# A change to a kernel

A Trainium2 kernel in Tile for eight cores. Each change is traced through the code before it is run; then its result is given, and at the end why.

## The inputs

From the reference program:

~~~python
D_MODEL = 1024
BATCH = 1
SEQ = 512
DEPTH = 2
DEC_BATCH = 1
DEC_SEQ = 1024
PAST_LEN = 128
N_MIXERS = 2
N_A_LAYERS = (DEPTH + 1) // 2
N_B_LAYERS = DEPTH // 2
A_HEADS = 8
A_Q_LORA = 384
A_KV_LORA = 256
A_NOPE = 128
A_ROPE = 64
A_V = 128
A_WIDTH = A_HEADS * A_V
A_IN = A_Q_LORA + A_KV_LORA + A_ROPE + A_WIDTH
ROPE_THETA = 10000.0
Q_BLOCK = 128
B_WIDTH = 2 * D_MODEL
B_GROUPS = 8
B_GROUP_DIM = B_WIDTH // B_GROUPS
B_CHUNK = 128
B_IN = 3 * B_WIDTH
RMS_EPS = 1e-6
LN_EPS = 1e-5
kernel_name = "hybrid_mla_gmlp_encoder"
_first_inputs = setup_float32
_narrow_inputs = setup_float32
~~~

The reference program's inputs, by name, type and shape, before any split over the cores:

~~~text
x_prompt: bfloat16 [1, 512, 1024]
x_sample: bfloat16 [1, 1024, 1024]
norm_g: bfloat16 [2, 1024]
final_g: bfloat16 [1024]
a_w_in: bfloat16 [1, 1024, 1728]
a_q_norm: bfloat16 [1, 384]
a_kv_norm: bfloat16 [1, 256]
a_w_q_up: bfloat16 [1, 384, 1536]
a_w_kv_up: bfloat16 [1, 256, 2048]
a_w_out: bfloat16 [1, 1024, 1024]
b_w_in: bfloat16 [1, 1024, 6144]
b_ln_g: bfloat16 [1, 2048]
b_ln_b: bfloat16 [1, 2048]
b_w_s: bfloat16 [1, 8, 128, 128]
b_b_s: bfloat16 [1, 8, 128]
b_w_out: bfloat16 [1, 2048, 1024]
~~~

## The kernel

This version passes the check below. Parts that the changes do not touch are left out, as marked.

~~~python
import contextlib
import ml_dtypes
import numpy as np
import concourse.bass as bass
import concourse.tile as tile
from concourse import mybir
from concourse.libnrt import (
    TRN2_NUM_CORES_PER_NODE,
    PhysicalAddress,
    get_dma_mask_from_physical,
    logical_to_physical_core_id,
)
G8 = [list(range(8))]
F32 = mybir.dt.float32
BF = mybir.dt.bfloat16
HF = mybir.dt.float16
AF = mybir.ActivationFunctionType
OP = mybir.AluOpType
AX = mybir.AxisListType
D = 1024
SCALE = float((128 + 64) ** -0.5)
def input_shard_spec():
    c = ("core_a", "core_b", "hbm")
    return {
        "x_prompt": (None, c, None),
        "x_sample": (None, c, None),
        "a_w_q_up": (None, None, c),
        "a_w_kv_up": (None, None, c),
    }
def _tables():
    inv = 10000.0 ** (-np.arange(0, 64, 2, dtype=np.float32) / 64)
    ang = np.arange(1024, dtype=np.float32)[:, None] * inv[None, :].astype(np.float32)
    ang = np.concatenate([ang, ang], axis=-1)
    cos, sin = np.cos(ang).astype(np.float32), np.sin(ang).astype(np.float32)
    qtab = np.concatenate([cos.T, sin.T], axis=0)
    sgn = np.concatenate([-sin[:, :32], sin[:, 32:]], axis=1)
    ktab = np.concatenate([cos, sgn], axis=1)
    return np.ascontiguousarray(qtab), np.ascontiguousarray(ktab)
def kernel(tc, ins, outs):
    nc = tc.nc
    qtab_np, ktab_np = _tables()
    qtab_d = nc.inline_tensor((qtab_np * SCALE).astype(np.float16), name="qtab_const")
# ... lines 43 to 46 left out
    quad_d = nc.inline_tensor(np.tile(np.eye(32, dtype=np.float32), (4, 4)), name="quad_const")
    pair_d = nc.inline_tensor(np.tile(np.eye(64, dtype=np.float32), (2, 2)), name="pair_const")
    es = contextlib.ExitStack()
    with es, tc.manual_schedule():
# ... lines 51 to 54 left out
        pss = es.enter_context(tc.psum_pool(name="pss", bufs=2))
        flip = [0]
        def big():
            return psb.tile([128, 1024], F32, name="psbig", tag="big")
        def small(shape=(128, 512), dt=F32, tag=None):
            if tag is None:
                flip[0] ^= 1
                tag = "sa" if flip[0] else "sb"
            return pss.tile(list(shape), dt, name="ps" + tag, tag=tag)
        ev_s = cst.tile([128, 2, 8, 3, 128], HF, name="ev_s")
        ev_p = cst.tile([128, 8, 6, 64], HF, name="ev_p")
        oall_s = cst.tile([128, 8, 128], HF, name="oall_s")
        oall_p = cst.tile([128, 8, 64], HF, name="oall_p")
        vp_all = cst.tile([128, 8, 128], BF, name="vp_all")
        svp_all = cst.tile([128, 8, 2, 64], BF, name="svp_all")
        fin1 = cst.tile([128, 2, 8, 256], BF, name="fin1")
        fin2 = cst.tile([128, 8, 512], BF, name="fin2")
# ... lines 72 to 74 left out
        ones_h = cst.tile([128, 128], HF, name="ones_h")
        nc.vector.memset(ones_h[:], 1.0)
        wz = cst.tile([128, 512], HF, name="wz")
        nc.vector.memset(wz[:], 0.0)
        mhalf = cst.tile([128, 4], F32, name="mhalf")
        nc.vector.memset(mhalf[:], -0.5)
        invn = cst.tile([128, 1], F32, name="invn")
        nc.vector.memset(invn[0:64, :], 1.0 / 384)
        nc.vector.memset(invn[64:128, :], 1.0 / 256)
        eps = cst.tile([128, 1], F32, name="eps")
        nc.vector.memset(eps[:], 1e-6)
        warm = big()
        def warm_up(n):
            for i in range(n):
                nc.tensor.matmul(warm[:, 0:512], lhsT=ones_h[:], rhs=wz[:], start=True, stop=True)
        warm_up(9)
        X = cst.tile([128, 3, 512], BF, name="X")
# ... lines 92 to 95 left out
        pairm = cst.tile([128, 128], F32, name="pairm")
        nc.scalar.dma_start(out=pairm[:], in_=pair_d[:, :])
        sq0 = sml.tile([128, 1], F32, name="sq0", tag="gl", bufs=1)
        nc.scalar.activation(sq0[:], eps[:, 0:1], AF.Sqrt)
        aes = contextlib.ExitStack()
        apool = aes.enter_context(tc.sbuf_pool(name="apool", bufs=1))
        W = {}
        w_in = ins["a_w_in"][0].rearrange("(k p) c -> p k c", p=128)
        w_outA = ins["a_w_out"][0].rearrange("(k p) c -> p k c", p=128)
        w_inB = ins["b_w_in"][0].rearrange("(k p) c -> p k c", p=128)
        w_outB = ins["b_w_out"][0].rearrange("(k p) c -> p k c", p=128)
        srcs = []
        for j in range(2):
            srcs.append((("wl", j), w_in[:, 4 * j:4 * j + 4, 0:704], 4, 704))
        for j in range(2):
            srcs.append((("ga", j), w_in[:, :, 704 + 512 * j:704 + 512 * (j + 1)], 8, 512))
        for j in range(2):
            srcs.append((("oa", j), w_outA[:, 4 * j:4 * (j + 1), :], 4, 1024))
        for nm, off in (("v", 2048), ("u", 0), ("g", 4096)):
            for j in range(4):
# ... lines 116 to 119 left out
        def prefetch(n=1, after=None):
            for _ in range(n):
                s = next(it, None)
                if s is None:
                    return
                key, src, a, b = s
                t = ring.tile([128, 4096], BF, name="w_%s%d" % key, tag="ring")
                tv = t[:, 0:a * b].rearrange("p (a b) -> p a b", a=a)
                d = nc.sync.dma_start(out=tv, in_=src)
                if after is not None:
                    tc.add_manual_dep(d.ins, after.ins.name, mybir.DependencyInfo(mybir.DependencyClass.Sync, mybir.DependencyReason.DATA))
                W[key] = tv
        def cload(eng, name, shape, dt, src, pool=cst):
            t = pool.tile(list(shape), dt, name=name)
            eng.dma_start(out=t[:], in_=src)
            return t
        identb = cload(nc.gpsimd, "identb", [128, 128], BF, identb_d[:, :])
        gr1 = cload(nc.gpsimd, "gr1", [16, 128], BF, ins["norm_g"].rearrange("l (k p) -> (l k) p", p=128))
        prefetch(1)
        ident = cload(nc.gpsimd, "ident", [128, 128], HF, ident_d[:, :])
        for h in range(2):
            nc.sync.dma_start(out=X[h * 64:(h + 1) * 64, 2, :], in_=x_p[:, h * 512:(h + 1) * 512])
        prefetch(1)
        pid = nc.gpsimd.partition_id()
        ktab_s = cload(nc.gpsimd, "ktab_s", [128, 128], F32, ktab_s_d[bass.ds(pid, 1), :, :].rearrange("o p c -> (o p) c"))
        ktab_p = cst.tile([128, 128], F32, name="ktab_p")
        nc.gpsimd.dma_start(out=ktab_p[64:128, :], in_=ktab_p_d[bass.ds(pid, 1), :, :].rearrange("o p c -> (o p) c"))
        gr2 = cst.tile([64, 128], BF, name="gr2")
        lng, lnb = ins["b_ln_g"][0], ins["b_ln_b"][0]
        nc.sync.dma_start(out=gr2[0:3, :], in_=ins["a_q_norm"][0].rearrange("(k p) -> k p", p=128))
        nc.sync.dma_start(out=gr2[3:5, :], in_=ins["a_kv_norm"][0].rearrange("(k p) -> k p", p=128))
        nc.sync.dma_start(out=gr2[5:21, :], in_=lng.rearrange("(k p) -> k p", p=128))
        nc.sync.dma_start(out=gr2[21:37, :], in_=lnb.rearrange("(k p) -> k p", p=128))
        gd = lng.rearrange("(g d p) -> g d p", d=2, p=128)
        nc.gpsimd.dma_start(out=gr2[37:39, :], in_=gd[bass.ds(pid, 1)].rearrange("o d p -> (o d) p"))
        gd = lnb.rearrange("(g d p) -> g d p", d=2, p=128)
        nc.gpsimd.dma_start(out=gr2[39:41, :], in_=gd[bass.ds(pid, 1)].rearrange("o d p -> (o d) p"))
        wkv = cload(nc.sync, "wkv", [128, 2, 256], BF, ins["a_w_kv_up"][0].rearrange("(k p) c -> p k c", p=128), apool)
        wq = cload(nc.sync, "wq", [128, 3, 192], BF, ins["a_w_q_up"][0].rearrange("(k p) c -> p k c", p=128), apool)
        prefetch(1)
        qtab = apool.tile([128, 1024], HF, name="qtab")
        def junk():
            return sml.tile([128, 512], BF, name="junk", tag="junk", bufs=2)
        def rstd_of(ss_ap, out_p, inv, eps, name):
            n = out_p.shape[-1]
            t = sml.tile([128, 4], F32, name=name + "_ms", tag="ms")
            nc.vector.tensor_scalar(t[:, 0:n], ss_ap, inv, eps, op0=OP.mult, op1=OP.add)
            nc.gpsimd.tensor_tensor(out_p, t[:, 0:n], mhalf[:, 0:n], op=OP.pow)
        def sq(src, acc, on_act):
            if on_act:
                nc.scalar.activation(junk()[:], src, AF.Square, accum_out=acc)
            else:
                nc.vector.scalar_tensor_tensor(junk()[:], src, 1.0, src, op0=OP.mult, op1=OP.mult, accum_out=acc)
        def root(src, out_s, out_r, scale, bias):
            nc.scalar.activation(out_s, src, AF.Sqrt, scale=scale, bias=bias)
            nc.vector.reciprocal(out_r, out_s)
        def scale_0(i, src, r, on_act=False):
            h0 = sml.tile([128, 512], HF, name="h0", tag="h0", bufs=3)
            if on_act:
                nc.scalar.activation(h0[:], src, AF.Copy, scale=r)
            else:
                nc.vector.tensor_scalar(h0[:], src, r, None, op0=OP.mult)
            return h0
        def scale_1(i, h0, g8, hT, tag=None):
            pT = small((128, 1024), HF, tag=tag)
            for j in range(4):
                nc.tensor.transpose(pT[:, j * 128:(j + 1) * 128], h0[:, j * 128:(j + 1) * 128], ident[:])
            nc.vector.tensor_tensor(
                hT[:, :, i * 64:(i + 1) * 64].rearrange("c (h j) t -> c h j t", h=2),
                pT[:, 0:512].rearrange("c (j h t) -> c h j t", j=4, h=2),
                g8.rearrange("c (h j) -> c h j", h=2).unsqueeze(3).to_broadcast([128, 2, 4, 64]), op=OP.mult)
# ... lines 191 to 194 left out
        ) as cc:
            s_ak, s_aq, s_ap, s_os, s_op, s_vp, s_svp, *s_fin = cc.sems
            hT = sml.tile([128, 8, 192], HF, name="hT", tag="hT", bufs=1)
            ssA = sml.tile([128, 3], F32, name="ssA", tag="ssq")
            X1 = cst.tile([128, 8, 192], F32, name="X1")
            sqB = cst.tile([128, 8, 192], BF, name="sqB")
            hR = sqB[:].bitcast(HF)[:, :, 0:128]
            gm1 = cst.tile([128, 16], F32, name="gm1")
            rsA = sml.tile([128, 6], F32, name="rsA", tag="rsA", bufs=1)
            epsx = sml.tile([128, 2], F32, name="epsx", tag="epsx", bufs=1)
# ... lines 205 to 218 left out
            nc.tensor.matmul(ptA[:, 0:2], lhsT=pairm[:], rhs=ssA[:, 0:2], start=True, stop=True)
            root(ptA[:, 0:2], rsA[:, 0:2], rsA[:, 2:4], 1.0 / D, eps[:, 0:1])
            for i in range(2):
                p0 = slice(i * 64, (i + 1) * 64)
                nc.vector.tensor_scalar(epsx[p0, 0:1], ptA[p0, i:i + 1], 1e-6 / D, 1e-12, op0=OP.mult, op1=OP.add)
                nc.vector.tensor_copy(epsx[p0, 1:2], rsA[p0, 2 + i:3 + i])
            warm_up(6)
            hs = [scale_0(0, X[:, 0], rsA[:, 2:3]), scale_0(1, X[:, 1], rsA[:, 3:4], True), None]
            def wl(k, a, b):
                return W[("wl", k // 4)][:, k % 4, a:b]
            K1, K2 = big(), big()
            ps_kv, ps_q = K1[:, 0:512], K2[:, 0:512]
            def lat_kv(ks):
                for k in ks:
                    nc.tensor.matmul(ps_kv[:, 0:320], lhsT=hR[:, k, :], rhs=wl(k, 384, 704), start=k == 0, stop=k == 7)
            def lat_q(ks):
                for k in ks:
                    nc.tensor.matmul(ps_q[:, 0:384], lhsT=hR[:, k, :], rhs=wl(k, 0, 384), start=k == 0, stop=k == 7)
            sq(X[:, 2], ssA[:, 2:3], True)
            lat_kv(range(4))
            lat_q(range(4))
            ptP = small(tag="sb")
            nc.tensor.matmul(ptP[:, 0:1], lhsT=pairm[:], rhs=ssA[:, 2:3], start=True, stop=True)
            scale_1(0, hs[0], gm1[:, 0:8], hT, "sa")
            scale_1(1, hs[1], gm1[:, 0:8], hT, "sa")
            nc.scalar.activation(rsA[:, 4:5], ptP[:, 0:1], AF.Sqrt, scale=1.0 / D, bias=eps[:, 0:1])
            lat_kv(range(4, 8))
            lat_q(range(4, 8))
            def lat_pm(ks):
                for k in ks:
                    f, l = k == 0, k == 7
                    nc.tensor.matmul(ps_p[0:64, 0:384], lhsT=hT[:, k, 128:192], rhs=wl(k, 0, 384), start=f, stop=l)
                    nc.tensor.matmul(ps_p[64:128, 0:320], lhsT=hT[:, k, 128:192], rhs=wl(k, 384, 704), start=f, stop=l)
            send_s = apool.tile([128, 6, 128], HF, name="send_s")
            send_p = apool.tile([128, 6, 64], HF, name="send_p")
            lat_s = apool.tile([128, 768], HF, name="lat_s")
            lat_p = apool.tile([128, 384], HF, name="lat_p")
            ss = sml.tile([128, 3], F32, name="lss", tag="lss")
            lrs = sml.tile([128, 3], F32, name="lrs", tag="lrs")
            def rope_k(psrc, tab, dst, lo, hi, nm):
                t1 = sml.tile([128, 64], F32, name=nm + "t1", tag="rk1", bufs=2)
                t2 = sml.tile([128, 64], F32, name=nm + "t2", tag="rk2", bufs=2)
                nc.vector.tensor_tensor(t1[lo:hi, :], psrc, tab[lo:hi, 0:64], op=OP.mult)
                nc.vector.tensor_tensor(t2[lo:hi, 0:32], psrc[:, 32:64], tab[lo:hi, 64:96], op=OP.mult)
                nc.vector.tensor_tensor(t2[lo:hi, 32:64], psrc[:, 0:32], tab[lo:hi, 96:128], op=OP.mult)
                nc.vector.tensor_tensor(dst.rearrange("p (a c) -> p a c", a=2), t1[lo:hi, :].unsqueeze(1).to_broadcast([hi - lo, 2, 64]),
                                        t2[lo:hi, :].unsqueeze(1).to_broadcast([hi - lo, 2, 64]), op=OP.add)
            sgA = apool.tile([128, 8, 192], BF, name="sgA")
            gps = {}
            def gate_mm(f):
                if f % 2 == 0:
                    gps[f // 2] = small(tag="sa")
                ps, wt = gps[f // 2], W[("ga", f // 4)]
                a = f % 2
                for k in range(8):
                    nc.tensor.matmul(ps[:, a * 192:(a + 1) * 192], lhsT=wt[:, k, (f % 4) * 128:(f % 4 + 1) * 128],
                                     rhs=hT[:, k, :], start=k == 0, stop=k == 7)
            def gate_act(f2):
                th = sml.tile([128, 384], F32, name="thA", tag="th", bufs=2)
                nc.scalar.activation(th[:], gps[f2][:, 0:384], AF.Tanh, scale=0.5)
                gps[f2] = (gps[f2], th)
            def gate_dve(f2):
                ps, th = gps[f2]
                nc.vector.scalar_tensor_tensor(sgA[:, f2 * 2:f2 * 2 + 2, :].rearrange("p a t -> p (a t)"),
                                               th[:], 1.0, ps[:, 0:384], op0=OP.add, op1=OP.mult)
            def gate_ev(f2):
                gate_act(f2)
                gate_dve(f2)
            later = []
            def gate(f2):
                gate_mm(2 * f2)
                gate_mm(2 * f2 + 1)
                gate_act(f2)
                later.append(lambda: gate_dve(f2))
            ktab_r = apool.tile([128, 128], F32, name="ktab_r")
            nc.vector.tensor_scalar(ktab_r[:], ktab_s[:], epsx[:, 1:2], None, op0=OP.mult)
            nc.scalar.activation(junk()[:, 0:256], ps_kv[:, 0:256], AF.Square, accum_out=ss[:, 1:2])
            root(ss[:, 1:2], ss[:, 1:2], lrs[:, 1:2], 1.0 / 256, epsx[:, 0:1])
            nc.vector.tensor_scalar(lat_s[:, 384:640], ps_kv[:, 0:256], lrs[:, 1:2], None, op0=OP.mult)
            rope_k(ps_kv[:, 256:320], ktab_r, lat_s[:, 640:768], 0, 128, "rs")
            nc.scalar.activation(junk()[:, 0:384], ps_q[:, 0:384], AF.Square, accum_out=ss[:, 0:1])
            nc.scalar.activation(ss[:, 0:1], ss[:, 0:1], AF.Sqrt, scale=1.0 / 384, bias=epsx[:, 0:1])
            def sq_p():
                j2 = junk()
                nc.scalar.activation(j2[0:64, 0:384], ps_p[0:64, 0:384], AF.Square, accum_out=ss[0:64, 2:3])
                nc.scalar.activation(j2[64:128, 0:256], ps_p[64:128, 0:256], AF.Square, accum_out=ss[64:128, 2:3])
            def rstd_lp():
                root(ss[:, 2:3], ss[:, 2:3], lrs[:, 2:3], invn[:, 0:1], eps[:, 0:1])
            def send(q, ts, pL):
                for j, t in enumerate(ts):
                    nc.tensor.transpose(pL[:, j * 128:(j + 1) * 128], lat_s[:, t * 128:(t + 1) * 128], ident[:])
                nc.vector.tensor_copy(send_s[:, 3 * q:3 * q + 3, :], pL[:, 0:384].rearrange("c (t n) -> c t n", t=3))
                sem = (s_ak, s_aq)[q]
                i_as = cc.remote_dma_broadcast_einops(
                    ev_s[:, q].rearrange("p r t n -> p r (t n)"), send_s[:, 3 * q:3 * q + 3, :].rearrange("p t n -> p (t n)"), remote_sem=sem, repeat="R p f -> S p R f")
                cc.wait_inc(sem, i_as, acquire=[ev_s[:, q]])
            pg = small((128, 1024), BF, tag="sa")
            nc.tensor.transpose(pg[:, 0:41], gr2[0:41, :], identb[0:41, 0:41])
            nc.vector.reciprocal(rsA[:, 5:6], rsA[:, 4:5])
            hs[2] = scale_0(2, X[:, 2], rsA[:, 5:6])
            send(0, (3, 4, 5), small((128, 1024), HF, tag="sb"))
            dq = nc.sync.dma_start(out=qtab[:], in_=qtab_d[:, :])
            tc.add_manual_dep(dq.ins, cc.last_trigger.ins.name, mybir.DependencyInfo(mybir.DependencyClass.Sync, mybir.DependencyReason.DATA))
            nc.vector.reciprocal(lrs[:, 0:1], ss[:, 0:1])
            nc.vector.tensor_scalar(lat_s[:, 0:384], ps_q[:, 0:384], lrs[:, 0:1], None, op0=OP.mult)
            gm2 = cst.tile([128, 41], F32, name="gm2")
            nc.vector.tensor_copy(gm2[:], pg[:, 0:41])
            wqh = apool.tile([128, 3, 256], HF, name="wqh")
            wkvh = apool.tile([128, 2, 256], HF, name="wkvh")
            for k in range(2):
                nc.scalar.activation(wkvh[:, k, :], wkv[:, k, :], AF.Copy, scale=gm2[:, 3 + k:4 + k])
            for k in range(3):
                nc.scalar.activation(wqh[:, k, 0:192], wq[:, k, :], AF.Copy, scale=gm2[:, k:k + 1])
            scale_1(2, hs[2], gm1[:, 0:8], hT, "sa")
            send(1, (0, 1, 2), small((128, 1024), HF, tag="sb"))
            nc.vector.tensor_scalar(wqh[:, :, 192:224], wqh[:, :, 160:192], -1.0, None, op0=OP.mult)
            nc.vector.tensor_copy(wqh[:, :, 224:256], wqh[:, :, 128:160])
            ps_p = big()[:, 0:512]
            lat_pm(range(8))
            sq_p()
            gate_mm(0)
            rstd_lp()
            rope_k(ps_p[64:128, 256:320], ktab_p, lat_p[64:128, 256:384], 64, 128, "rp")
            gate_mm(1)
            nc.vector.tensor_scalar(lat_p[:, 0:256], ps_p[:, 0:256], lrs[:, 2:3], None, op0=OP.mult)
            nc.vector.tensor_scalar(lat_p[0:64, 256:384], ps_p[0:64, 256:384], lrs[0:64, 2:3], None, op0=OP.mult)
            QT = apool.tile([128, 1536], HF, name="QT")
            QR = apool.tile([128, 1536], HF, name="QR")
            KT = apool.tile([128, 1536], HF, name="KT")
            V = apool.tile([128, 12, 128], HF, name="V")
            def lat(t, c):
                if c < 2:
                    return ev_s[:, int(t < 3), 4 * c:4 * c + 4, t % 3, :]
                return ev_p[:, :, t, :]
            def r3(ap, c):
                return ap.rearrange("p (r n) -> p r n", r=4 if c < 2 else 8)
            def proj_k(c, tag="sa", dve=False):
                ck = small(tag=tag)
                for k in range(2):
                    nc.tensor.matmul(r3(ck[:], c), lhsT=wkvh[:, k, 0:128], rhs=lat(3 + k, c), start=k == 0, stop=k == 1)
                (nc.vector.tensor_copy if dve else nc.scalar.copy)(KT[:, c * 512:(c + 1) * 512], ck[:])
            def proj_q(c, tag="sa"):
                cq = small(tag=tag)
                for k in range(3):
                    nc.tensor.matmul(r3(cq[:], c), lhsT=wqh[:, k, 0:128], rhs=lat(k, c), start=k == 0, stop=k == 2)
                nc.scalar.activation(QT[:, c * 512:(c + 1) * 512], cq[:], AF.Copy, scale=SCALE)
            def proj_r(c, tag="sa"):
                cr = small(tag=tag)
                for k in range(3):
                    nc.tensor.matmul(r3(cr[:], c), lhsT=wqh[:, k, 128:256], rhs=lat(k, c), start=k == 0, stop=k == 2)
                tb = qtab[:, 512:1024] if c == 1 else qtab[:, 0:512]
                nc.vector.tensor_tensor(QR[:, c * 512:(c + 1) * 512], cr[:], tb, op=OP.mult)
            def proj_v(c, tag="sa", act=False):
                cv = small(tag=tag)
                for i in range(4):
                    for k in range(2):
                        if c < 2:
                            nc.tensor.matmul(cv[:, i * 128:(i + 1) * 128], lhsT=ev_s[:, 0, 4 * c + i, k, :], rhs=wkvh[:, k, 128:256], start=k == 0, stop=k == 1)
                        else:
                            for a in range(2):
                                nc.tensor.matmul(cv[a * 64:(a + 1) * 64, i * 128:(i + 1) * 128], lhsT=ev_p[:, 2 * i + a, 3 + k, :], rhs=wkvh[:, k, 128:256],
                                                 start=k == 0, stop=k == 1)
                (nc.scalar.copy if act else nc.vector.tensor_copy)(V[:, c * 4:(c + 1) * 4, :], cv[:].rearrange("p (i d) -> p i d", i=4))
            osend_s = apool.tile([128, 8, 128], HF, name="osend_s")
            osend_p = apool.tile([128, 8, 64], HF, name="osend_p")
            st8 = {}
            NU = 10
            def subs(u):
                if u < 8:
                    return [(u * 128, 0, 0, 8)]
                return [(1024 + ((u - 8) * 2 + i) * 128, 512 * i, 8, 4) for i in range(2)]
            def att_S(u):
                S = big()
                for q0, off, v0, nk in subs(u):
                    for i, c in enumerate((0, 1) if u < 8 else (2,)):
                        o = S[:, off + i * 512:off + (i + 1) * 512]
                        nc.tensor.matmul(o, lhsT=QT[:, q0:q0 + 128], rhs=KT[:, c * 512:(c + 1) * 512], start=True, stop=False)
                        nc.tensor.matmul(r3(o, c), lhsT=QR[:, q0:q0 + 128], rhs=lat(5, c), start=False, stop=True)
                n = len(subs(u))
                nm = sml.tile([128, 2], F32, name="nm", tag="nm")
                nc.vector.reduce_max(nm[:, 0:n], S[:].rearrange("p (a c) -> p a c", a=n), axis=AX.X, negate=True)
                Pt = apool.tile([128, 1024], HF, name="Pt", tag="Pt", bufs=3)
                l = sml.tile([128, 2], F32, name="l", tag="l")
                w = 1024 // n
                for i in range(n):
                    nc.scalar.activation(Pt[:, i * w:(i + 1) * w], S[:, i * w:(i + 1) * w], AF.Exp, bias=nm[:, i:i + 1], accum_out=l[:, i:i + 1])
                st8[u] = (Pt, l)
            def att_T(u):
                Pt, l = st8[u]
                n = len(subs(u))
                r = sml.tile([128, 2], F32, name="r", tag="r")
                nc.vector.reciprocal(r[:, 0:n], l[:, 0:n])
                dgs = []
                for i in range(n):
                    dg = sml.tile([128, 128], HF, name="dg", tag="dg", bufs=5)
                    nc.gpsimd.tensor_scalar(dg[:], ident[:], r[:, i:i + 1], 0.5, op0=OP.mult, op1=OP.mult)
                    dgs.append(dg)
                PT = apool.tile([128, 1024], HF, name="PT", tag="PT", bufs=3)
                tp = small((128, 1024), HF, tag="sa")
                for kt in range(8):
                    nc.tensor.transpose(tp[:, kt * 128:(kt + 1) * 128], Pt[:, kt * 128:(kt + 1) * 128], ident[:])
                nc.vector.tensor_copy(PT[:], tp[:])
                st8[u] = (PT, dgs)
            blk = {"n": 0, "dg": []}
            def att_rb(u):
                _, dgs = st8[u]
                blk["dg"] += dgs
                if len(blk["dg"]) == 4:
                    rb = small(tag="sb")
                    for i in range(4):
                        nc.tensor.matmul(rb[:, i * 128:(i + 1) * 128], lhsT=ones_h[:], rhs=blk["dg"][i][:], start=True, stop=True)
                    rbs = sml.tile([128, 512], F32, name="rbs", tag="rbs", bufs=1)
                    nc.scalar.copy(rbs[:], rb[:])
                    blk["rbs"] = rbs
                    blk["dg"] = []
            def att_PV(u):
                PT, dgs = st8[u]
                for q0, off, v0, nk in subs(u):
                    j = blk["n"] % 4
                    if j == 0:
                        blk["po"] = small(tag="sb")
                    po = blk["po"]
                    for kt in range(nk):
                        nc.tensor.matmul(po[:, j * 128:(j + 1) * 128], lhsT=V[:, v0 + kt, :], rhs=PT[:, off + kt * 128:off + (kt + 1) * 128], start=kt == 0, stop=kt == nk - 1)
                    if j == 3:
                        later.append(lambda c=blk["n"] // 4, po=po, rbs=blk["rbs"]: evac(c, po, rbs))
                    blk["n"] += 1
            def evac(c, po, rbs):
                if c < 2:
                    dst = osend_s[:, 4 * c:4 * c + 4, :].rearrange("p s n -> p (s n)")
                else:
                    dst = osend_p[:].rearrange("p s n -> p (s n)")
                nc.vector.tensor_tensor(dst, po[:], rbs[:], op=OP.mult)
                if c == 1:
                    i_os = cc.remote_dma_broadcast_einops(oall_s[:], osend_s[:], remote_sem=s_os, rearrange="R p S f -> S p R f")
                    cc.wait_inc(s_os, i_os, acquire=[oall_s[:]])
            def flush():
                for fn in later:
                    fn()
                later.clear()
            ogT = apool.tile([128, 8, 192], HF, name="ogT")
            proj_k(0, "sa")
            proj_k(1, "sb", True)
            pL2 = small((128, 1024), HF, tag="sb")
            for j in range(3):
                nc.tensor.transpose(pL2[:, j * 128:(j + 1) * 128], lat_p[:, j * 128:(j + 1) * 128], ident[:])
            nc.vector.tensor_copy(send_p[:].rearrange("c (h j) t -> c h j t", h=2), pL2[:, 0:384].rearrange("c (j h t) -> c h j t", j=3, h=2))
            i_ap = cc.remote_dma_broadcast_einops(
                ev_p[:].rearrange("p r t n -> p r (t n)"), send_p[:].rearrange("p t n -> p (t n)"), remote_sem=s_ap, repeat="R p f -> S p R f")
            t_ap = cc.last_trigger
            cc.wait_inc(s_ap, i_ap, acquire=[ev_p[:]])
            prefetch(1, t_ap)
            ws = cload(nc.sync, "ws", [128, 8, 128], BF, ins["b_w_s"][0].rearrange("g p q -> p g q"), apool)
# ... lines 472 to 476 left out
            fgt = cst.tile([128, 512], BF, name="fgt")
            for h in range(2):
                nc.sync.dma_start(out=fgt[h * 64:(h + 1) * 64, :], in_=ins["final_g"][h * 512:(h + 1) * 512].partition_broadcast(64))
            fgq = cst.tile([128, 256], BF, name="fgq")
# ... lines 481 to 483 left out
            wsT = cst.tile([128, 8, 128], BF, name="wsT")
            wsr = cst.tile([128, 2, 128], BF, name="wsr")
            bsh = cst.tile([128, 8, 128], BF, name="bsh")
            bsho = cst.tile([128, 128], F32, name="bsho")
            bias_s = cst.tile([128, 16, 128], HF, name="bias_s")
            bias_o = cst.tile([128, 2, 128], F32, name="bias_o")
            wdup = cst.tile([128, 2, 2, 64], BF, name="wdup")
# ... lines 491 to 493 left out
            nc.gpsimd.tensor_scalar(bsh[:], bs_raw[:], 0.5, 1.0, op0=OP.mult, op1=OP.mult)
            def prep_1(_):
                pW = small((128, 1024), BF, tag="sb")
                for g in range(8):
                    nc.tensor.transpose(pW[:, g * 128:(g + 1) * 128], ws[:, g, :], identb[:])
                nc.scalar.activation(wsT[:].rearrange("p g q -> p (g q)"), pW[:], AF.Copy, scale=0.5)
            def prep_2(_):
                pW2 = small((128, 1024), BF, tag="sb")
                for qh in range(2):
                    nc.tensor.transpose(pW2[:, qh * 128:(qh + 1) * 128], wdup[:, qh].rearrange("p d c -> p (d c)"), identb[:])
                nc.scalar.activation(wsr[:].rearrange("p a b -> p (a b)"), pW2[:, 0:256], AF.Copy, scale=0.5)
            fill = {0: [(prep_1, 0)], 1: [(prep_2, 0), (proj_k, 2)], 2: [(gate, 2)], 3: [(proj_q, 2)], 4: [(proj_r, 2)],
                    5: [(lambda c: proj_v(c, act=True), 2)]}
            proj_v(0, "sa", True)
            proj_v(1, "sb")
            nc.scalar.activation(sq0[:], eps[:, 0:1], AF.Tanh)
            gate_act(0)
            proj_r(0, "sb")
            proj_q(0, "sa")
            gate_dve(0)
            proj_r(1, "sb")
            att_S(0)
            proj_q(1, "sa")
            att_S(1)
            gate(1)
# ... lines 519 to 527 left out
            def res(a):
                pp[a] = big()[:, 0:512] if a < 2 else small(tag="sb")[:]
                for h in ((a,) if a < 2 else (0, 1)):
                    for c in range(4):
                        for i in ((0, 1) if a < 2 else (2,)):
                            o = c * 128 + i * 64 if a < 2 else (h * 4 + c) * 64
                            nc.tensor.matmul(pp[a][:, o:o + 64], lhsT=X[:, i, c * 128:(c + 1) * 128], rhs=identb[:, h * 64:(h + 1) * 64], start=o == 0, stop=False)
# ... lines 535 to 550 left out
            i_op = cc.remote_dma_broadcast_einops(oall_p[:], osend_p[:], remote_sem=s_op, rearrange="R p S f -> S p R f")
            cc.wait_inc(s_op, i_op, acquire=[oall_p[:]])
            prefetch(2)
            gl = sml.tile([128, 1], F32, name="gl", tag="gl", bufs=1)
            nc.scalar.activation(gl[:], eps[:, 0:1], AF.Sqrt)
            hT2 = cst.tile([128, 8, 192], HF, name="hT2")
            rbc = cst.tile([128, 192], F32, name="rbc")
            TK = {0: (0, 128), 1: (128, 192)}
# ... lines 559 to 561 left out
                def mm(f, k):
                    o = (f % 4) * 128 if a < 2 else f * 64
                    nc.tensor.matmul(pp[a][:, o:o + n], lhsT=W[("oa", k // 4)][:, k % 4, f * 128:(f + 1) * 128], rhs=ogT[:, k, t0:t0 + n],
                                     start=False, stop=k == 7 and f % (last + 1) == last)
# ... lines 566 to 573 left out
            def statB(p):
                t0, t1 = TK[p]
                for f in range(8):
                    nc.tensor.matmul(B4[:, t0:t1], lhsT=ones_h[:], rhs=sqB[:, f, t0:t1], start=f == 0, stop=f == 7)
                nc.scalar.activation(rbc[:, t0:t1], B4[:, t0:t1], AF.Sqrt, scale=1.0 / D, bias=eps[:, 0:1])
                nc.vector.reciprocal(rbc[:, t0:t1], rbc[:, t0:t1])
                for f in range(8):
                    nc.vector.scalar_tensor_tensor(hT2[:, f, t0:t1], X1[:, f, t0:t1], gm1[:, 8 + f:9 + f], rbc[:, t0:t1], op0=OP.mult, op1=OP.mult)
# ... lines 582 to 603 left out
            vs = bpool.tile([128, 2048], BF, name="vs")
            vp = bpool.tile([128, 8, 128], BF, name="vp")
            uT = bpool.tile([128, 16, 192], BF, name="uT")
            svT = bpool.tile([128, 16, 128], BF, name="svT")
            svp_send = bpool.tile([128, 2, 8, 64], BF, name="svp_send")
            sT = bpool.tile([128, 16, 192], BF, name="sT")
            X1b = bpool.tile([128, 8, 192], BF, name="X1b")
            nc.gpsimd.tensor_copy(X1b[:], X1[:])
            def v_s(j, ps=None, mid=None):
                wt = W[("v", j)]
                ps = small() if ps is None else ps
                for k in range(8):
                    if k == 4 and mid is not None:
                        mid()
                    nc.tensor.matmul(ps[:, 0:512], lhsT=hT2[:, k, 0:128], rhs=wt[:, k, :], start=k == 0, stop=k == 7)
                if j == 0:
                    nc.scalar.activation(gl[:], eps[:, 0:1], AF.Gelu)
                nc.scalar.activation(vs[:, j * 512:(j + 1) * 512], ps[:, 0:512], AF.Gelu)
            def v_p(j):
                wv = W[("v", j)].rearrange("p k (s h d) -> p k s h d", s=2, h=2)
                ps = small()
                for k in range(8):
                    for h in range(2):
                        nc.tensor.matmul(ps[h * 64:(h + 1) * 64, 0:256].rearrange("p (s d) -> p s d", s=2), lhsT=hT2[:, k, 128:192], rhs=wv[:, k, :, h, :],
                                         start=k == 0, stop=k == 7)
                nc.scalar.activation(vp[:, 2 * j:2 * j + 2, :].rearrange("p s d -> p (s d)"), ps[:, 0:256], AF.Gelu)
# ... lines 630 to 642 left out
            stp = sml.tile([128, 2, 6], F32, name="stp", tag="stp")
            for j in range(2):
                nc.vector.bn_stats(stp[:, j, :], vp[:, 4 * j:4 * j + 4, :].rearrange("p s d -> p (s d)"))
            mvp = sml.tile([128, 2], F32, name="mvp", tag="mvp")
            nc.vector.bn_aggr(mvp[:], stp[:])
            m2 = sml.tile([128, 1], F32, name="m2", tag="m2")
            nc.vector.tensor_tensor(m2[:], mvp[:, 0:1], mvp[:, 0:1], op=OP.mult)
            nc.vector.tensor_tensor(mvp[:, 1:2], mvp[:, 1:2], m2[:], op=OP.add)
            rv = sml.tile([128, 2], F32, name="rv", tag="rv")
            def send_vp():
                pm = small()
                nc.tensor.matmul(pm[:, 0:2], lhsT=pairm[:], rhs=mvp[:], start=True, stop=True)
                mvq = sml.tile([128, 2], F32, name="mvq", tag="mvq")
                nc.vector.tensor_scalar(mvq[:], pm[:, 0:2], 0.5, None, op0=OP.mult)
                m3 = sml.tile([128, 1], F32, name="m3", tag="m3")
# ... lines 658 to 662 left out
                i_vp = cc.remote_dma_broadcast_einops(vp_all[:], vp[:], remote_sem=s_vp, rearrange="R p S f -> S p R f")
                cc.wait_inc(s_vp, i_vp, acquire=[vp_all[:]])
                t_vp.append(cc.last_trigger)
            t_vp = []
            v_s(3, None, send_vp)
            prefetch(2, t_vp[0])
            st = sml.tile([128, 4, 6], F32, name="st", tag="st")
            for j in range(4):
                nc.vector.bn_stats(st[:, j, :], vs[:, j * 512:(j + 1) * 512])
            mv = sml.tile([128, 2], F32, name="mv", tag="mv")
# ... lines 673 to 675 left out
            def feat_tiles(key, j, cb, mid=None):
                wt = W[(key, j)]
                for a2 in range(2):
                    ps = small()
                    for a in range(2):
                        f = a2 * 2 + a
                        for k in range(8):
                            nc.tensor.matmul(ps[:, a * 192:(a + 1) * 192], lhsT=wt[:, k, f * 128:(f + 1) * 128], rhs=hT2[:, k, :],
                                             start=k == 0, stop=k == 7)
                    cb(j * 4 + a2 * 2, ps)
                    if mid is not None:
                        mid(a2)
            def u_cb(f, ps):
                nc.scalar.activation(uT[:, f:f + 2, :].rearrange("p a t -> p (a t)"), ps[:, 0:384], AF.Gelu)
            def mix_s(f4):
                pv = small()
                for a in range(4):
                    f = f4 * 4 + a
                    nc.tensor.matmul(pv[:, a * 128:(a + 1) * 128], lhsT=vs[:, f * 128:(f + 1) * 128], rhs=wsT[:, f // 2, :], start=True, stop=True)
                for a in range(4):
                    f = f4 * 4 + a
                    nc.vector.scalar_tensor_tensor(svT[:, f, :], pv[:, a * 128:(a + 1) * 128], gm2[:, 5 + f:6 + f], bias_s[:, f, :], op0=OP.mult, op1=OP.add)
            def mix_p(h):
                pv = small()
                for c in range(4):
                    for qh in range(2):
                        nc.tensor.matmul(pv[:, c * 128:(c + 1) * 128], lhsT=vp_all[h * 64:(h + 1) * 64, 2 * c + qh, :], rhs=wsr[h * 64:(h + 1) * 64, qh, :],
                                         start=qh == 0, stop=qh == 1)
                nc.vector.scalar_tensor_tensor(svp_send[:, h].rearrange("p (c a) n -> p c (a n)", c=4), pv[:].rearrange("p (c n) -> p c n", c=4),
                                               gm2[:, 37 + h:38 + h], bias_o[:, h, :].unsqueeze(1).to_broadcast([128, 4, 128]), op0=OP.mult, op1=OP.add)
# ... lines 706 to 709 left out
            i_svp = cc.remote_dma_broadcast_einops(svp_all[:], svp_send[:], remote_sem=s_svp, rearrange="R p t S f -> S p R t f")
            cc.wait_inc(s_svp, i_svp, acquire=[svp_all[:]])
            prefetch(2, cc.last_trigger)
            feat_tiles("u", 2, u_cb, lambda a2: mix_s(a2))
# ... lines 714 to 717 left out
            def g_cb(f, ps):
                th = sml.tile([128, 384], F32, name="thB", tag="th", bufs=2)
                nc.scalar.activation(th[:], ps[:, 0:384], AF.Tanh, scale=0.5)
                sg = sml.tile([128, 384], BF, name="sgB", tag="sgB", bufs=2)
                nc.vector.scalar_tensor_tensor(sg[:], th[:], 1.0, ps[:, 0:384], op0=OP.add, op1=OP.mult)
                if f == 0:
                    nc.vector.tensor_tensor(uT[:, :, 128:192], uT[:, :, 128:192], svp_all[:].rearrange("p r t n -> p (r t) n"), op=OP.mult)
                nc.vector.tensor_tensor(sT[:, f:f + 2, :].rearrange("p a t -> p (a t)"), sg[:], uT[:, f:f + 2, :].rearrange("p a t -> p (a t)"), op=OP.mult)
# ... lines 726 to 729 left out
            fss = sml.tile([128, 4], F32, name="fss", tag="fss", bufs=1)
            PC = [(128, 64, 0), (0, 64, 0), (64, 32, 2), (96, 32, 3)]
            def store(i):
                t0, nt, a = PC[i]
                with tc.If(pid_sp == 0):
                    if i == 0:
                        o = outs[0][0].rearrange("(r t) (q c) -> q t r c", t=64, q=2)
                    else:
                        o = outs[1][0].rearrange("(r a t) (q c) -> a q t r c", a=128 // nt, t=nt, q=128 // nt)[a]
                    for q in range(128 // nt):
                        nc.sync.dma_start(out=o[q], in_=fin[i][q * nt:(q + 1) * nt])
# ... lines 741 to 754 left out
            def fin_b(i, ps):
                nt = PC[i][1]
                w = nt * 8
                yg = bpool.tile([128, 512], BF, name="yg", tag="yg", bufs=2)
                rs = sml.tile([128, 3], F32, name="frs", tag="rs")
# ... lines 760 to 765 left out
                for arm in tc.SwitchCoreId([mybir.EngineType.Pool], n=4 * TRN2_NUM_CORES_PER_NODE):
                    rank = arm.logical % 8
                    base = arm.logical - rank
                    def phys(r):
                        return logical_to_physical_core_id(base + r, arm.node_id_4, trn_type="TRN2")
# ... lines 771 to 774 left out
                    else:
                        n = sum(bin(get_dma_mask_from_physical(phys(r), dst)).count("1") for r in range(1, 8))
                        cc.wait_inc(s_fin[i], n, acquire=[fin_all[i]])
            ps = None
            for i in range(4):
# ... lines 780 to 790 left out
~~~

## The check

Each version is built for the chip and then run in the instruction-level simulator with its race detector on. The run must end, and the outputs must be finite and agree with the reference within bounds. A version can fail by a data race, a semaphore race, a deadlock, NaN or inf, wrong values, a read of memory that it has not written, or a refusal by the build. The simulator fills memory that was never written with NaN and refuses most reads of bytes that still belong to an earlier tile. Tile gives a tile its slot at its first write; tiles of one tag take their slots in the order in which the code first writes them, while other ready work may be reordered; a deadlock over slots is found when the kernel is built. The race detector takes semaphore waits and drains, with what follows from them, as order. Queue order serves between TensorE's matmuls and transposes, except in the row-tile case below; on another engine it does not order a compute instruction's write after an earlier compute instruction's read, whatever the distance. It also counts as data races, when nothing orders them, two engines on one PSUM bank and 32-partition quadrant, reads included; two matmuls from different row tiles of one tiling mode into one bank and quadrant; and two Pool instructions in which different Q7 cores both read or both write the same 16 partitions, the cores being counted from each operand's start partition. A wait on an engine's compute instruction covers its earlier compute instructions. Most reads of SBUF or PSUM bytes last written under another tensor's name are refused, padding included.

## Change 1, to the kernel above

~~~diff
--- before.py
+++ after.py
@@ -105,8 +105,8 @@
         w_inB = ins["b_w_in"][0].rearrange("(k p) c -> p k c", p=128)
         w_outB = ins["b_w_out"][0].rearrange("(k p) c -> p k c", p=128)
         srcs = []
-        for j in range(2):
-            srcs.append((("wl", j), w_in[:, 4 * j:4 * j + 4, 0:704], 4, 704))
+        srcs.append((("wl", 0), w_in[:, :, 384:704], 8, 320))
+        srcs.append((("wl", 1), w_in[:, :, 0:384], 8, 384))
         for j in range(2):
             srcs.append((("ga", j), w_in[:, :, 704 + 512 * j:704 + 512 * (j + 1)], 8, 512))
         for j in range(2):
@@ -135,7 +135,7 @@
             return t
         identb = cload(nc.gpsimd, "identb", [128, 128], BF, identb_d[:, :])
         gr1 = cload(nc.gpsimd, "gr1", [16, 128], BF, ins["norm_g"].rearrange("l (k p) -> (l k) p", p=128))
-        prefetch(1)
+        prefetch(2)
         ident = cload(nc.gpsimd, "ident", [128, 128], HF, ident_d[:, :])
         for h in range(2):
             nc.sync.dma_start(out=X[h * 64:(h + 1) * 64, 2, :], in_=x_p[:, h * 512:(h + 1) * 512])
@@ -148,16 +148,18 @@
         lng, lnb = ins["b_ln_g"][0], ins["b_ln_b"][0]
         nc.sync.dma_start(out=gr2[0:3, :], in_=ins["a_q_norm"][0].rearrange("(k p) -> k p", p=128))
         nc.sync.dma_start(out=gr2[3:5, :], in_=ins["a_kv_norm"][0].rearrange("(k p) -> k p", p=128))
+        wkv = cload(nc.sync, "wkv", [128, 2, 256], BF, ins["a_w_kv_up"][0].rearrange("(k p) c -> p k c", p=128), apool)
         nc.sync.dma_start(out=gr2[5:21, :], in_=lng.rearrange("(k p) -> k p", p=128))
         nc.sync.dma_start(out=gr2[21:37, :], in_=lnb.rearrange("(k p) -> k p", p=128))
         gd = lng.rearrange("(g d p) -> g d p", d=2, p=128)
         nc.gpsimd.dma_start(out=gr2[37:39, :], in_=gd[bass.ds(pid, 1)].rearrange("o d p -> (o d) p"))
         gd = lnb.rearrange("(g d p) -> g d p", d=2, p=128)
         nc.gpsimd.dma_start(out=gr2[39:41, :], in_=gd[bass.ds(pid, 1)].rearrange("o d p -> (o d) p"))
-        wkv = cload(nc.sync, "wkv", [128, 2, 256], BF, ins["a_w_kv_up"][0].rearrange("(k p) c -> p k c", p=128), apool)
-        wq = cload(nc.sync, "wq", [128, 3, 192], BF, ins["a_w_q_up"][0].rearrange("(k p) c -> p k c", p=128), apool)
-        prefetch(1)
+        wq = apool.tile([128, 3, 192], BF, name="wq")
         qtab = apool.tile([128, 1024], HF, name="qtab")
+        def load_after(trigger, out, in_):
+            d = nc.sync.dma_start(out=out, in_=in_)
+            tc.add_manual_dep(d.ins, trigger.ins.name, mybir.DependencyInfo(mybir.DependencyClass.Sync, mybir.DependencyReason.DATA))
         def junk():
             return sml.tile([128, 512], BF, name="junk", tag="junk", bufs=2)
         def rstd_of(ss_ap, out_p, inv, eps, name):
@@ -222,33 +224,21 @@
                 p0 = slice(i * 64, (i + 1) * 64)
                 nc.vector.tensor_scalar(epsx[p0, 0:1], ptA[p0, i:i + 1], 1e-6 / D, 1e-12, op0=OP.mult, op1=OP.add)
                 nc.vector.tensor_copy(epsx[p0, 1:2], rsA[p0, 2 + i:3 + i])
-            warm_up(6)
+            warm_up(4)
             hs = [scale_0(0, X[:, 0], rsA[:, 2:3]), scale_0(1, X[:, 1], rsA[:, 3:4], True), None]
-            def wl(k, a, b):
-                return W[("wl", k // 4)][:, k % 4, a:b]
-            K1, K2 = big(), big()
-            ps_kv, ps_q = K1[:, 0:512], K2[:, 0:512]
+            ps_kv, ps_q = small(tag="sb"), big()[:, 0:512]
             def lat_kv(ks):
                 for k in ks:
-                    nc.tensor.matmul(ps_kv[:, 0:320], lhsT=hR[:, k, :], rhs=wl(k, 384, 704), start=k == 0, stop=k == 7)
+                    nc.tensor.matmul(ps_kv[:, 0:320], lhsT=hR[:, k, :], rhs=W[("wl", 0)][:, k, :], start=k == 0, stop=k == 7)
             def lat_q(ks):
                 for k in ks:
-                    nc.tensor.matmul(ps_q[:, 0:384], lhsT=hR[:, k, :], rhs=wl(k, 0, 384), start=k == 0, stop=k == 7)
-            sq(X[:, 2], ssA[:, 2:3], True)
-            lat_kv(range(4))
-            lat_q(range(4))
-            ptP = small(tag="sb")
-            nc.tensor.matmul(ptP[:, 0:1], lhsT=pairm[:], rhs=ssA[:, 2:3], start=True, stop=True)
-            scale_1(0, hs[0], gm1[:, 0:8], hT, "sa")
-            scale_1(1, hs[1], gm1[:, 0:8], hT, "sa")
-            nc.scalar.activation(rsA[:, 4:5], ptP[:, 0:1], AF.Sqrt, scale=1.0 / D, bias=eps[:, 0:1])
-            lat_kv(range(4, 8))
-            lat_q(range(4, 8))
+                    nc.tensor.matmul(ps_q[:, 0:384], lhsT=hR[:, k, :], rhs=W[("wl", 1)][:, k, :], start=k == 0, stop=k == 7)
+            lat_kv(range(8))
             def lat_pm(ks):
                 for k in ks:
                     f, l = k == 0, k == 7
-                    nc.tensor.matmul(ps_p[0:64, 0:384], lhsT=hT[:, k, 128:192], rhs=wl(k, 0, 384), start=f, stop=l)
-                    nc.tensor.matmul(ps_p[64:128, 0:320], lhsT=hT[:, k, 128:192], rhs=wl(k, 384, 704), start=f, stop=l)
+                    nc.tensor.matmul(ps_p[0:64, 0:384], lhsT=hT[:, k, 128:192], rhs=W[("wl", 1)][:, k, :], start=f, stop=l)
+                    nc.tensor.matmul(ps_p[64:128, 0:320], lhsT=hT[:, k, 128:192], rhs=W[("wl", 0)][:, k, :], start=f, stop=l)
             send_s = apool.tile([128, 6, 128], HF, name="send_s")
             send_p = apool.tile([128, 6, 64], HF, name="send_p")
             lat_s = apool.tile([128, 768], HF, name="lat_s")
@@ -291,13 +281,15 @@
                 gate_act(f2)
                 later.append(lambda: gate_dve(f2))
             ktab_r = apool.tile([128, 128], F32, name="ktab_r")
-            nc.vector.tensor_scalar(ktab_r[:], ktab_s[:], epsx[:, 1:2], None, op0=OP.mult)
+            scale_1(0, hs[0], gm1[:, 0:8], hT, "sa")
             nc.scalar.activation(junk()[:, 0:256], ps_kv[:, 0:256], AF.Square, accum_out=ss[:, 1:2])
             root(ss[:, 1:2], ss[:, 1:2], lrs[:, 1:2], 1.0 / 256, epsx[:, 0:1])
             nc.vector.tensor_scalar(lat_s[:, 384:640], ps_kv[:, 0:256], lrs[:, 1:2], None, op0=OP.mult)
+            nc.vector.tensor_scalar(ktab_r[:], ktab_s[:], epsx[:, 1:2], None, op0=OP.mult)
             rope_k(ps_kv[:, 256:320], ktab_r, lat_s[:, 640:768], 0, 128, "rs")
-            nc.scalar.activation(junk()[:, 0:384], ps_q[:, 0:384], AF.Square, accum_out=ss[:, 0:1])
-            nc.scalar.activation(ss[:, 0:1], ss[:, 0:1], AF.Sqrt, scale=1.0 / 384, bias=epsx[:, 0:1])
+            sq(X[:, 2], ssA[:, 2:3], True)
+            warm_up(3)
+            lat_q(range(4))
             def sq_p():
                 j2 = junk()
                 nc.scalar.activation(j2[0:64, 0:384], ps_p[0:64, 0:384], AF.Square, accum_out=ss[0:64, 2:3])
@@ -312,36 +304,47 @@
                 i_as = cc.remote_dma_broadcast_einops(
                     ev_s[:, q].rearrange("p r t n -> p r (t n)"), send_s[:, 3 * q:3 * q + 3, :].rearrange("p t n -> p (t n)"), remote_sem=sem, repeat="R p f -> S p R f")
                 cc.wait_inc(sem, i_as, acquire=[ev_s[:, q]])
+            send(0, (3, 4, 5), small((128, 1024), HF, tag="sa"))
+            load_after(cc.last_trigger, wq[:], ins["a_w_q_up"][0].rearrange("(k p) c -> p k c", p=128))
+            lat_q(range(4, 8))
+            nc.scalar.activation(junk()[:, 0:384], ps_q[:, 0:384], AF.Square, accum_out=ss[:, 0:1])
+            nc.scalar.activation(ss[:, 0:1], ss[:, 0:1], AF.Sqrt, scale=1.0 / 384, bias=epsx[:, 0:1])
+            ptP = small(tag="sb")
+            nc.tensor.matmul(ptP[:, 0:1], lhsT=pairm[:], rhs=ssA[:, 2:3], start=True, stop=True)
+            root(ptP[:, 0:1], rsA[:, 4:5], rsA[:, 5:6], 1.0 / D, eps[:, 0:1])
+            hs[2] = scale_0(2, X[:, 2], rsA[:, 5:6])
             pg = small((128, 1024), BF, tag="sa")
             nc.tensor.transpose(pg[:, 0:41], gr2[0:41, :], identb[0:41, 0:41])
-            nc.vector.reciprocal(rsA[:, 5:6], rsA[:, 4:5])
-            hs[2] = scale_0(2, X[:, 2], rsA[:, 5:6])
-            send(0, (3, 4, 5), small((128, 1024), HF, tag="sb"))
-            dq = nc.sync.dma_start(out=qtab[:], in_=qtab_d[:, :])
-            tc.add_manual_dep(dq.ins, cc.last_trigger.ins.name, mybir.DependencyInfo(mybir.DependencyClass.Sync, mybir.DependencyReason.DATA))
             nc.vector.reciprocal(lrs[:, 0:1], ss[:, 0:1])
             nc.vector.tensor_scalar(lat_s[:, 0:384], ps_q[:, 0:384], lrs[:, 0:1], None, op0=OP.mult)
+            warm_up(2)
+            scale_1(2, hs[2], gm1[:, 0:8], hT, "sa")
             gm2 = cst.tile([128, 41], F32, name="gm2")
             nc.vector.tensor_copy(gm2[:], pg[:, 0:41])
+            send(1, (0, 1, 2), small((128, 1024), HF, tag="sa"))
+            load_after(cc.last_trigger, qtab[:], qtab_d[:, :])
+            scale_1(1, hs[1], gm1[:, 0:8], hT, "sa")
+            ps_p = small(tag="sb")
+            lat_pm(range(8))
+            sq_p()
             wqh = apool.tile([128, 3, 256], HF, name="wqh")
             wkvh = apool.tile([128, 2, 256], HF, name="wkvh")
             for k in range(2):
-                nc.scalar.activation(wkvh[:, k, :], wkv[:, k, :], AF.Copy, scale=gm2[:, 3 + k:4 + k])
+                nc.vector.tensor_scalar(wkvh[:, k, :], wkv[:, k, :], gm2[:, 3 + k:4 + k], None, op0=OP.mult)
+            gate_mm(0)
+            gate_mm(1)
+            rstd_lp()
+            rope_k(ps_p[64:128, 256:320], ktab_p, lat_p[64:128, 256:384], 64, 128, "rp")
+            nc.vector.tensor_scalar(lat_p[:, 0:256], ps_p[:, 0:256], lrs[:, 2:3], None, op0=OP.mult)
+            nc.vector.tensor_scalar(lat_p[0:64, 256:384], ps_p[0:64, 256:384], lrs[0:64, 2:3], None, op0=OP.mult)
             for k in range(3):
-                nc.scalar.activation(wqh[:, k, 0:192], wq[:, k, :], AF.Copy, scale=gm2[:, k:k + 1])
-            scale_1(2, hs[2], gm1[:, 0:8], hT, "sa")
-            send(1, (0, 1, 2), small((128, 1024), HF, tag="sb"))
+                nc.vector.tensor_scalar(wqh[:, k, 0:192], wq[:, k, :], gm2[:, k:k + 1], None, op0=OP.mult)
             nc.vector.tensor_scalar(wqh[:, :, 192:224], wqh[:, :, 160:192], -1.0, None, op0=OP.mult)
             nc.vector.tensor_copy(wqh[:, :, 224:256], wqh[:, :, 128:160])
-            ps_p = big()[:, 0:512]
-            lat_pm(range(8))
-            sq_p()
-            gate_mm(0)
-            rstd_lp()
-            rope_k(ps_p[64:128, 256:320], ktab_p, lat_p[64:128, 256:384], 64, 128, "rp")
-            gate_mm(1)
-            nc.vector.tensor_scalar(lat_p[:, 0:256], ps_p[:, 0:256], lrs[:, 2:3], None, op0=OP.mult)
-            nc.vector.tensor_scalar(lat_p[0:64, 256:384], ps_p[0:64, 256:384], lrs[0:64, 2:3], None, op0=OP.mult)
+            nc.scalar.activation(sq0[:], eps[:, 0:1], AF.Tanh)
+            gate_act(0)
+            gate_mm(2)
+            gate_dve(0)
             QT = apool.tile([128, 1536], HF, name="QT")
             QR = apool.tile([128, 1536], HF, name="QR")
             KT = apool.tile([128, 1536], HF, name="KT")
@@ -457,9 +460,9 @@
                     fn()
                 later.clear()
             ogT = apool.tile([128, 8, 192], HF, name="ogT")
-            proj_k(0, "sa")
-            proj_k(1, "sb", True)
-            pL2 = small((128, 1024), HF, tag="sb")
+            proj_k(0, "sb")
+            proj_k(1, "sb")
+            pL2 = small((128, 1024), HF, tag="sa")
             for j in range(3):
                 nc.tensor.transpose(pL2[:, j * 128:(j + 1) * 128], lat_p[:, j * 128:(j + 1) * 128], ident[:])
             nc.vector.tensor_copy(send_p[:].rearrange("c (h j) t -> c h j t", h=2), pL2[:, 0:384].rearrange("c (j h t) -> c h j t", j=3, h=2))
@@ -498,24 +501,23 @@
                     nc.tensor.transpose(pW[:, g * 128:(g + 1) * 128], ws[:, g, :], identb[:])
                 nc.scalar.activation(wsT[:].rearrange("p g q -> p (g q)"), pW[:], AF.Copy, scale=0.5)
             def prep_2(_):
-                pW2 = small((128, 1024), BF, tag="sb")
+                pW2 = small((128, 1024), BF, tag="sa")
                 for qh in range(2):
                     nc.tensor.transpose(pW2[:, qh * 128:(qh + 1) * 128], wdup[:, qh].rearrange("p d c -> p (d c)"), identb[:])
                 nc.scalar.activation(wsr[:].rearrange("p a b -> p (a b)"), pW2[:, 0:256], AF.Copy, scale=0.5)
-            fill = {0: [(prep_1, 0)], 1: [(prep_2, 0), (proj_k, 2)], 2: [(gate, 2)], 3: [(proj_q, 2)], 4: [(proj_r, 2)],
+            fill = {0: [(proj_k, 2)], 1: [(gate, 2)], 2: [(prep_1, 0)], 6: [(prep_2, 0)], 3: [(proj_q, 2)], 4: [(proj_r, 2)],
                     5: [(lambda c: proj_v(c, act=True), 2)]}
             proj_v(0, "sa", True)
             proj_v(1, "sb")
-            nc.scalar.activation(sq0[:], eps[:, 0:1], AF.Tanh)
-            gate_act(0)
+            gate_mm(3)
+            gate_act(1)
             proj_r(0, "sb")
             proj_q(0, "sa")
-            gate_dve(0)
+            gate_dve(1)
             proj_r(1, "sb")
             att_S(0)
             proj_q(1, "sa")
             att_S(1)
-            gate(1)
             for u in range(8):
                 att_T(u)
                 flush()
~~~

### Trace

1. The diff, hunk by hunk.
   - `srcs`: `wl` becomes a kv tile (8×320, columns 384:704) and a q tile (8×384, columns 0:384) in `ring`.
   - `prefetch(1)` becomes `prefetch(2)` early; the later one after `wq` goes.
   - `wkv` loads earlier; `wq` becomes an `apool` tile filled by `load_after`.
   - `warm_up(6)` becomes 4, with 3 and 2 added later. `ps_kv` moves to tag "sb"; `ps_q` stays in `big`.
   - `scale_1`, `sq(X[:, 2])`, `lat_q`, `ptP`, `pg`, both `send` calls, `lat_pm` and `ps_p` are reordered; `ps_p` moves to "sb". `send` tiles go to "sa".
   - `wkvh` and `wqh` scaling moves from ScalarE to VectorE. `gate_act(0)` and `gate_mm(2)` come earlier, and `gate(1)` is split up.
   - `proj_k(0)` and `proj_k(1)` both use "sb" and ScalarE; `pL2` uses "sa"; `prep_2` uses "sa"; `fill` is reordered.

2. Does the prefetch count still serve `W`? The iterator gives `wl0`, `wl1`, `ga0`, .... The early `prefetch(2)` yields both `wl` tiles; the unchanged `prefetch(1)` after the `X[..., 2]` loads yields `ga0`. The total is three, as before, so `prefetch(1, t_ap)` still yields `ga1`. Sizes are 8·320 = 2560 and 8·384 = 3072, within the 4096 columns of a ring tile. `lat_kv` reads `W[("wl", 0)][:, k, :]`, 320 wide, into `ps_kv[:, 0:320]`; `lat_q` reads 384 into 384. In `lat_pm`, partitions 0:64 take the q tile and 64:128 the kv tile, as the old column ranges did. The columns match.

3. Who fills `wq` before `wqh`? `load_after(cc.last_trigger, wq[:], ...)` stands after `send(0, ...)`; the first reader is `nc.vector.tensor_scalar(wqh[:, k, 0:192], wq[:, k, :], ...)`, later. Could the sync queue block something that the trigger needs? Send 0 needs `lat_s[:, 384:768]`, which needs `wl0`, `X` and `ktab_s`. `pg` needs `gr2`. Their sync loads are all issued before this wait. `qtab` waits for send 1, which needs `lat_s[:, 0:384]` from `ps_q` and `lrs[:, 0:1]`; none of that reads `wq` or `qtab`. The chain has no return edge.

4. `big` slots; the `psb` line is left out, so two slots are inferred from the old `K1, K2 = big(), big()` being in use together. `warm` now stays live through `warm_up(2)`. Does a third tile arise meanwhile? `ps_q = big()[:, 0:512]` is the only printed one; `ps_kv` and `ps_p` left the tag. `att_S(0)` takes the slot of `warm` after `warm_up(2)`, and `att_S(1)` that of `ps_q` after `lat_s[:, 0:384]` is written. Both releases precede in code. `warm_up(3)` with `start=True` clears bits only in its own bank, so it does not touch the open group in `ps_q`.

5. The open `ps_q` group: `lat_q(range(4))` starts with `k == 0`; the transposes of `send(0)` go to an "sa" bank; `lat_q(range(4, 8))` continues with `start` false and stops at 7. The Trainium skill's PSUM page says that a start clears bits over its bank and written quadrants, and no start hits this bank between. The sum is kept.

6. "sb" order by first write: `ps_kv`, `ptP`, `ps_p`, `proj_k(0)`, `proj_k(1)`, `proj_v(1)`, `proj_r(0)`, `proj_r(1)`. The tag of `ptA` is left out; its printed readers (`root`, `epsx`) precede. `ps_p` needs `ps_kv` freed: its last reader is `rope_k(..., "rs")`, ahead of send 0. `proj_k(0)` needs `ptP` freed by `root`. `proj_k(1)` needs `ps_p` freed; its last reader is the second `lat_p` `tensor_scalar`, before `proj_k`. Each release is earlier on its engine.

7. "sa" order: `pT(0)`, `pL(send 0)`, `pg`, `pT(2)`, `pL(send 1)`, `pT(1)`, `gps[0]`, `gps[1]`, `pL2`, `proj_v(0)`, `proj_q(0)`, `proj_q(1)`. Suspicion: does `pL(send 1)` need `pg` while the copy of `pg` stands behind it? `nc.vector.tensor_copy(gm2[:], pg[:, 0:41])` is written before `send(1, ...)`, and on VectorE directly follows the `scale_1(2)` multiply, whose transposes precede. Next, `pL2` with `gps[0]` and `gps[1]` both held: `gate_dve(0)` frees `gps[0]` first, and its inputs are complete after `gate_act(0)`. `proj_v(0)` then reuses `pL2`'s slot while `gps[1]` waits for `gate_mm(3)`. `proj_q(0, "sa")` takes `proj_v(0)`'s slot after its ScalarE copy. No cycle.

8. `hT` before its readers: `scale_1(2)` writes columns 128:192 before `lat_pm`; `scale_1(0)` and `scale_1(1)` write the rest before `gate_mm(0)`, which reads all 192. `hs[2]` needs `rsA[:, 5:6]`, produced by `root(ptP[:, 0:1], ...)` just above it, after `sq(X[:, 2], ssA[:, 2:3], True)`. `h0` has 3 buffers for three tiles. Every byte has a writer.

9. Bank sharing between ScalarE and VectorE. `ps_kv`: the Square by ScalarE, then VectorE reads through `lrs[:, 1:2]`, which comes from that Square's sum; `rope_k` follows on VectorE. `ps_p`: `sq_p` reads on ScalarE, `rstd_lp` turns that sum into `lrs[:, 2:3]`, and `rope_k` stands behind the reciprocal on VectorE. `ps_q`: Square, Sqrt, reciprocal, then the `tensor_scalar`. Each reader is held by data or stands on VectorE behind one that is. `lat_pm` writes two column halves with all 128 rows, so no row tiles differ. `pg` uses 41 rows, but the slot's neighbours are separated from it by VectorE reads of `pT(0)` and `pg`.

10. VectorE legality: `wkvh` and `wqh` have a bf16 input, an fp16 SBUF output and `gm2` columns as fp32 `[128, 1]` scalars. The Vector page allows per-partition scalars at their own dtype. The writes of `wqh[:, :, 192:256]` come after all three `k` scalings. This closes.

11. Gates: `gate_mm(2)` creates `gps[1]`; `gate_mm(3)` adds columns 192:384 of the same bank. Its `start` clears bits after group 2 has stopped, and data stay. `gate_act(1)` then `gate_dve(1)` replace `gate(1)`, so `sgA[:, 2:4]` is still written, before the attention loop. `gate(2)` reads `ga1`, already issued by `prefetch(1, t_ap)`.

12. `fill`: `proj_k(2)` at 0, `proj_q(2)` at 3, `proj_r(2)` at 4 and `proj_v(2)` at 5 precede the units 8 and 9 that read them if the loop runs two S ahead, as the two `att_S` calls before it suggest; part of the loop is left out. `gate(2)` at 1 holds one "sa" slot until the flush after `att_T(2)`, whose `tp` takes the other. `prep_1` in "sb" at 2 meets at most `po` of block 0; `pW` is freed by its own ScalarE copy before `rb` at the fourth unit. `prep_2` at 6 uses "sa" and is freed at once. The printed reader of `wsr` is `mix_p`, much later; any reader in left-out lines cannot be judged. The printed part closes.

13. Semaphores: `send(0)` with `s_ak`, `send(1)` with `s_aq` and then `s_ap` keep their order, and each keeps its `wait_inc`. `proj_k(2)` at trip 0 waits for `ev_p`, sent before it with no dependence on that trip, so no core holds another.

14. Weighing: no printed line gives a fault. The riskiest new access is the "sa" chain around `pg`, closed by the `gm2` copy standing before `send(1)`; next is the live `gps[1]` beside `pL2`, closed by `gate_dve(0)`. The remaining doubt lies in the left-out loop body and a possible early reader of `wsr`. The forecast is a pass.

Verdict before the run: it passes the check (chance of passing: 84 in 100).

### Result

The version passed the check.

## Why change 1 passed

A near version deadlocked:

~~~text
concourse.bass_interp.DeadlockException: Deadlock detected!
Tile pssa_403 (needed by I-404, InstMatmult from kernel.py::466) is waiting for a slot of tag 'sa' of pool 'pss' (bufs=2); all of that tag's slots are held by pssa_344, pssa_379.
If the tiles on a line above must be live at the same time, raise bufs= for their tag or give some of them another tag.
Core 0, ins I-405, InstMatmult from kernel.py::466 deadlocked waiting for instruction I-404, InstMatmult from kernel.py::466 to start in instruction I-405
Core 0, ins I-406, InstMatmult from kernel.py::466 deadlocked waiting for instruction I-405, InstMatmult from kernel.py::466 to start in instruction I-406
[cut]
~~~

From that version to this one:

~~~diff
--- before.py
+++ after.py
@@ -345,4 +345,5 @@
             gate_act(0)
             gate_mm(2)
+            gate_dve(0)
             QT = apool.tile([128, 1536], HF, name="QT")
             QR = apool.tile([128, 1536], HF, name="QR")
@@ -507,5 +508,4 @@
             fill = {0: [(proj_k, 2)], 1: [(gate, 2)], 2: [(prep_1, 0)], 6: [(prep_2, 0)], 3: [(proj_q, 2)], 4: [(proj_r, 2)],
                     5: [(lambda c: proj_v(c, act=True), 2)]}
-            gate_dve(0)
             proj_v(0, "sa", True)
             proj_v(1, "sb")
~~~

The place most likely to break was tag "sa" of pool `pss`, which has two slots. `gate_mm(0)` takes one for `gps[0]` and `gate_mm(2)` takes the other for `gps[1]`. The next tile of that tag in code order is `pL2 = small((128, 1024), HF, tag="sa")`, first written by its transposes. It can get a slot only when the last reader of `gps[0]` has finished. That reader is `nc.vector.scalar_tensor_tensor(sgA[...], th[:], 1.0, ps[:, 0:384], ...)` inside `gate_dve(0)`.

In this version `gate_dve(0)` stands directly after `gate_mm(2)`, before `pL2`, so the slot is free in time. `gps[1]` may then stay live until `gate_dve(1)`: `pL2`, `proj_v(0, "sa", True)` and `proj_q(0, "sa")` take turns in the other slot.

The near version had `gate_dve(0)` only after `fill`, just before `proj_v(0, "sa", True)`, hence behind `pL2`. Its message says that a matmul-class instruction needs a tile of tag 'sa' while `pssa_344` and `pssa_379` hold both slots. By the hunk headers, line 466 of the near version is the `nc.tensor.transpose` into `pL2`, so the waiting `pssa_403` is `pL2`. The two tiles of the tag first written just before it are `gps[0]` and `gps[1]`, and each still had a reader to come, so they are the two holders. The message gives the slot shortage; the rule that tiles of a tag are first written in code order comes from the check's description.

On a chip. No chip run of this version is shown, and a pass in the simulator leaves that open.

The trace in hindsight. The forecast was right. Step 7 decided it: it named `pL2` "with `gps[0]` and `gps[1]` both held" and closed it by `gate_dve(0)`, the line whose later place deadlocks the near version.

In step 9, the "two column halves" that `lat_pm` writes are halves of the PE array's columns: the outputs start at PSUM partitions 0 and 64. Both matmuls contract over all 128 rows, so no row tiles differ, as the step says.

Step 4 is wrong to speak of an open group in `ps_q` at `warm_up(3)`: that call stands before `lat_q(range(4))`, which opens the group, and `warm_up(2)` stands after `lat_q(range(4, 8))`, which ends it. Its conclusion does not change.

Step 4 inferred two `big` slots. Step 6 left the tag of `ptA` open, and step 12 guessed at the left-out loop. The pass settles for the check the doubts about that loop and an early reader of `wsr`.

To carry over. When a change keeps two PSUM tiles of a two-slot tag live across other work under `tc.manual_schedule()`, check that the last reader of one is written before the first write of the tag's next tile.
